# A change to a kernel

A Trainium2 kernel in raw Bass. Each change is traced through the code before it is run; then its result is given, and at the end why.

## The inputs

From the reference program:

~~~python
D_MODEL = 2048
BATCH = 1
SEQ = 256
DEPTH = 1
N_BRANCH = 4
BRANCH_WIDTH = D_MODEL // 4
LRU_WIDTH = BRANCH_WIDTH
LRU_BLOCKS = 8
LRU_BLOCK_DIM = LRU_WIDTH // LRU_BLOCKS
LRU_CONV = 4
LRU_C = 8.0
POOL_WIDTH = BRANCH_WIDTH
POOL_WINDOWS = (2, 4, 8, 16)
POOL_GROUPS = 4
POOL_GROUP_DIM = POOL_WIDTH // POOL_GROUPS
SCONV_WIDTH = BRANCH_WIDTH
SCONV_K = 3
ATTN_HEADS = 8
HEAD_DIM = BRANCH_WIDTH // ATTN_HEADS
ATTN_WIDTH = ATTN_HEADS * HEAD_DIM
Q_BLOCK = 128
D_FF = 4 * D_MODEL
EPS = 1e-6
IN_SIZES = (LRU_WIDTH, POOL_WIDTH, 3 * SCONV_WIDTH, 3 * ATTN_WIDTH, ATTN_HEADS, N_BRANCH * D_MODEL)
N_IN = sum(IN_SIZES)
HEAD_DIM_2 = 64
A_HEADS = 8
A_WIDTH = A_HEADS * HEAD_DIM_2
DILATED_PAIRS = ((128, 1), (512, 4), (2048, 16))
B_WIDTH = 512
CONV_WIDTH = 31
C_Q_HEADS = 16
C_KV_HEADS = 2
C_WIDTH = C_Q_HEADS * HEAD_DIM_2
C_WINDOW = 128
MIX_WIDTH = A_WIDTH + B_WIDTH + C_WIDTH
IN_WIDTH = sum(IN_WIDTHS)
D_FF_2 = -(-(8 * D_MODEL) // (3 * 256)) * 256
BLOCK = 128
def setup_inputs(seed=0):
    out = dict(first_inputs(seed))
    for name, value in second_inputs(seed + 1).items():
        if name != "x":
            out[name + "_2"] = value
    return out
def setup_inputs(seed=0):
    import zlib
    import numpy as np
    out = dict(_drawn_inputs(seed))
    spreads = {}
    factors = {'lru_br': 8.0,
     'lru_bi': 8.0,
     'q_norm_g': 4.522,
     'k_norm_g': 4.631,
     'norm1_g_2': 8.0,
     'a_q_g_2': 8.0,
     'a_k_g_2': 8.0,
     'conv_b_2': 26.001,
     'conv_ln_g_2': 45.395,
     'conv_ln_b_2': 43.936,
     'c_q_g_2': 8.0,
     'c_k_g_2': 8.0,
     'c_sinks_2': 129.716,
     'norm2_g_2': 6.291}
    for name, (base, spread) in spreads.items():
        noise = np.random.default_rng([zlib.crc32(name.encode()), seed]).standard_normal(out[name].shape)
        drawn = base * np.exp(spread * noise) if base else spread * noise
        out[name] = __import__('jax').numpy.asarray(drawn.astype(out[name].dtype))
    for name, factor in factors.items():
        out[name] = (out[name] * factor).astype(out[name].dtype)
    return out
~~~

## The kernel

This version passes the check below. Parts that the changes do not touch are left out, as marked.

~~~python
from contextlib import ExitStack
import numpy as np
import concourse.bass as bass
from concourse import mybir
F32 = mybir.dt.float32
F32R = mybir.dt.float32r
I32 = mybir.dt.int32
ALU = mybir.AluOpType
ACT = mybir.ActivationFunctionType
AX = mybir.AxisListType
P = 128
T = 256
MT = T // P
D = 2048
KT = D // P
NW = 512
# ... lines 17 to 22 left out
CT = W // P
NB = 4
HEADS = 8
HD = 64
# ... lines 27 to 42 left out
NPAR = 50
B_QG, B_KG, B_FB, B_SINK = 0, 64, 128, 136
NBC = 152
READERS = (
# ... lines 47 to 50 left out
    + "AAAAAAAA"
    + "DDDD" * 3
# ... lines 53 to 67 stand in the diff
        sem = lambda name: ctx.enter_context(nc.semaphore(name))
        base = -(-nc.sbuf_base // 32) * 32
        room = (nc.sbuf_usable_end - base) // KB - 1
        ctx.enter_context(nc.sbuf_tensor("arena", [P, room * 256], F32))
        def at(name, kb, shape, dtype=F32):
            return nc.alloc_sbuf_tensor_at(name, shape, dtype, offset=base + int(kb * KB))
# ... lines 74 to 76 left out
        opA_hi = at("opA_hi", 64, [P, KT, T], F32R)
        opA_lo = at("opA_lo", 80, [P, KT, T], F32R)
        opB_hi = at("opB_hi", 96, [P, KT, T], F32R)
        opB_lo = at("opB_lo", 112, [P, KT, T], F32R)
        xres = at("xres", 128, [P, MT, D])
        stage = at("stage", 144, [P, MT, NW])
        gainB = at("gainB", 148, [P, D])
# ... lines 84 to 86 left out
        ident = at("ident", c0, [P, P])
# ... lines 88 to 98 left out
        c1 = c0 + 8.25
# ... lines 100 to 110 left out
        negmax, rowsum, rinv = small(16), small(16), small(16)
# ... lines 112 to 131 left out
        q_aug = at("q_aug", c1 + 31, [P, MT * HEADS, AUG])
        k_aug = at("k_aug", c1 + 35.25, [P, MT * HEADS, AUG])
        c2 = c1 + 39.5
        assert c2 <= room, (c2, room)
# ... lines 136 to 143 stand in the diff
        u_sb = at("u_sb", 156, [P, MT, W])
        sig_sb = at("sig_sb", 160, [P, MT, W])
        tap_ring = at("tap_ring", 156, [P, 2, CT, T])
        y2T = at("y2T", c1 + 24.5, [P, CT, T])
        hT = at("hT", c1, [P, CT, CP + T])
# ... lines 149 to 156 left out
        win_mask = at("win_mask", c1 + 34.5, [P, T])
        dil_mask = at("dil_mask", c1 + 35.5, [P, T])
# ... lines 159 to 162 left out
        near = at("near", c1 + 39.5, [P, P])
        far = at("far", c1 + 40, [P, P])
        assert c1 + 40.5 <= room, (c1, room)
        k_tok = at("k_tok", 156, [P, MT, W])
        kdT = at("kdT", 160, [P, CT, T])
# ... lines 168 to 175 stand in the diff
        negmax2, rowsum2, rinv2, sink_e = [stat2(k) for k in range(4)]
        nsink = smalls2[:, 192:208]
# ... lines 178 to 186 left out
        turned = sem("turned")
        op_hi = sem("op_hi")
        op_lo = sem("op_lo")
        staged = sem("staged")
        x_in = [sem(f"x_in{j}") for j in range(UN)]
# ... lines 192 to 212 left out
        y_hi, y_lo = sem("y_hi"), sem("y_lo")
        f_split, f_mm, f_tok, f_abs, f_exp, f_log, f_cum, cum_mm = [
# ... lines 215 to 223 stand in the diff
            sem("h2_" + n) for n in ("sq", "sum", "root", "scaled")]
        glu_ready, conv_dve = sem("glu_ready"), sem("conv_dve")
# ... lines 226 to 228 left out
        mix_hi, conf_hi, conf_lo = sem("mix_hi"), sem("conf_hi"), sem("conf_lo")
        masks_raw, mults_ready, masks_ready = sem("masks_raw"), sem("mults_ready"), sem("masks_ready")
        sink_arg, sink_exp = sem("sink_arg"), sem("sink_exp")
# ... lines 232 to 242 left out
            def done(self, ins):
                self.need(self.mark(ins))
# ... lines 245 to 254 left out
        def load_unit(eng, group, j, w, kt, col, cols=NW):
# ... lines 256 to 260 left out
        def hi_unit(eng, group, j, cols=NW):
# ... lines 262 to 267 left out
        def lo_unit(eng, group, j, cols=NW):
# ... lines 269 to 273 left out
        def unit_products(eng, group, j, pair, hi, lo, kt, first, last, cols=NW, mid=None):
            s = j % SPL
            for half in range(HV):
# ... lines 277 to 288 left out
                for i in tiles:
                    for m in range(MT):
                        mm = eng.matmul(acc[:, pair, m, 0:cols], hi[:, kt + i, m * P:(m + 1) * P], wlo[:, s, i, 0:cols],
                                        start=False, stop=last and i == UK - 1)
            mm.then_inc(units_used, 1)
        def pair_free(eng, run, i=0, runs_a=0, runs_d=0):
# ... lines 295 to 299 left out
            eng.wait_ge(read_act if who == "A" else read_dve, count * MT + (i * (step * MT) if step else 0))
        def turn(eng, src, before):
            for m in range(MT):
                if not (isinstance(before, int) and before == 0):
                    eng.wait_ge(op_lo, before + m - 1)
                for c in range(CT):
                    tr = eng.transpose(tp[:, m, c * P:(c + 1) * P], src(m, c), ident[:, :])
# ... lines 307 to 313 stand in the diff
            for m in range(MT):
                eng.wait_ge(op_hi, before + m + 1)
                eng.tensor_tensor(lo[:, kt:kt + CT, m * P:(m + 1) * P],
                                  tp[:, m].rearrange("p (c t) -> p c t", c=CT),
                                  hi[:, kt:kt + CT, m * P:(m + 1) * P].bitcast(F32),
                                  ALU.subtract).then_inc(op_lo, 1)
# ... lines 320 to 325 stand in the diff
        LOOP2_RUNS, LOOP2_UNITS = 12, 12 * UN
        OUT2 = ([(k, n + m, k == K_CONV, k == K_WIN0) for n in (0, 2) for k in (K_CONV, K_WIN0) for m in range(2)]
                + [(k, n, True, True) for k in (K_WIN1, K_DIL) for n in range(UN)])
# ... lines 329 to 341 stand in the diff
                self.scores, self.probs, self.probsT = bufs
                self.negmax, self.rowsum, self.rinv = stats
                self.mask, self.sinks = masks, sinks
                self.first = set_ * len(GROUPS)
# ... lines 346 to 348 left out
        attentions = [Attention(
            0, lambda h: qT[0:AUG, h, :], lambda h: kT[0:AUG, h, :], lambda h, kt: v_sb[:, kt, h * HD:(h + 1) * HD],
            lambda tile: tp[:, tile], (scores, probs, probsT), (negmax, rowsum, rinv), mask)]
        def windowed(a):
# ... lines 353 to 364 stand in the diff
        TURNS2 = {15: ("q10", 0, q_tok[:, 0], 0), 16: ("q11", 0, q_tok[:, 0], 1),
                  24: ("q20", 2, q_tok[:, 1], 0), 25: ("q21", 2, q_tok[:, 1], 1),
                  32: ("k30", 4, k_tok, 0), 33: ("k31", 4, k_tok, 1)}
# ... lines 368 to 386 stand in the diff
                for r, name in ((R_CONV, "lru_conv_w"), (R_SC, "sconv_w"), (R_CONV2, "conv_w_2")):
                    w = t[name][0]
                    sp.dma_start(rows_par[r:r + w.shape[0], :], w).then_inc(rows_in, 16)
                for r, name in ((R_CONVB, "lru_conv_b"), (R_BR, "lru_br"), (R_BI, "lru_bi"), (R_LAM, "lru_lambda"),
                                (R_PSCALE, "pool_scale"), (R_CONV2B, "conv_b_2"), (R_LNG, "conv_ln_g_2"),
                                (R_LNB, "conv_ln_b_2")):
                    sp.dma_start(rows_par[r:r + 1, :], t[name]).then_inc(rows_in, 16)
                for r, name in ((R_AQG, "a_q_g_2"), (R_CQG, "c_q_g_2"), (R_AKG, "a_k_g_2"), (R_CKG, "c_k_g_2")):
                    sp.dma_start(rows_par[r:r + 1, :].rearrange("p (h d) -> p h d", d=HD),
                                 t[name].unsqueeze(1).to_broadcast([1, W // HD, HD])).then_inc(rows_in, 16)
            def broadcast_load():
                sp.dma_start(f_raw[:, :, :], w_in[:, :, IN_F:IN_GATE]).then_inc(f_in, 16)
                for c, name in ((B_QG, "q_norm_g"), (B_KG, "k_norm_g"), (B_FB, "forget_b"), (B_SINK, "c_sinks_2")):
                    n = t[name].shape[1]
                    sp.dma_start(bcast[:, c:c + n], t[name][0].partition_broadcast(P)).then_inc(bc_in, 16)
            def group_weights_load():
                sp.wait_ge(pads, 2)
                for dst, name in ((wr_sb, "lru_wr"), (wi_sb, "lru_wi")):
                    for b in range(2):
                        sp.dma_start(dst[b * HD:(b + 1) * HD, :, b * HD:(b + 1) * HD],
# ... lines 407 to 421 stand in the diff
            for k in range(NB):
                load_unit(sp, G_GATE0 + NB, k, w_br, CT * k, 0)
# ... lines 424 to 475 left out
        def _(pool):
# ... lines 477 to 560 left out
            n0 = own.mark(pool.memset(win_mask[:, :], 0.0))
# ... lines 562 to 577 left out
            pool.tensor_tensor(dil_mask[:, 0:P], near[:, :], far[:, :], ALU.add).then_inc(masks_ready, 1)
            pool.wait_ge(read_act, readers_before(R_HEAD2 + 2, "A") * MT)
            pool.tensor_tensor(stage[:, :, :], u_sb[:, :, :], sig_sb[:, :, :], ALU.mult).then_inc(glu_ready, 1)
# ... lines 581 to 587 stand in the diff
            def evac(run, out, func=ACT.Copy, done=None, cols=NW):
                act.wait_ge(units_used, UN * (run + 1) if done is None else done)
                for m in range(MT):
                    act.activation(out(m), acc[:, run % 2, m, 0:cols], func, scale=rstd[:, m:m + 1]).then_inc(read_act, 1)
            def relu_evac(run, done):
                evac(run, lambda m: stage[:, m, :], ACT.Relu, done)
            def side_copy(n, out):
                act.wait_ge(side_turned, n + 1)
                rows = out.shape[0]
                act.activation(out, tp[0:rows, n % 2].rearrange("p (c t) -> p c t", c=CT), ACT.Copy).then_inc(side_read, 1)
# ... lines 598 to 600 left out
            def norm_squares(norm, n):
                act.wait_ge(x_in[n], 32)
# ... lines 603 to 612 left out
                act.activation(hroot[:, :], hsum[:, :], ACT.Sqrt).then_inc(head_root, 1)
            def exps(a, g):
# ... lines 615 to 642 stand in the diff
                hi_unit(act, 0, j)
                if j:
                    turned_hi(act, T_XN + j * MT, opA_hi, j * CT)
                norm_squares(0, j)
            norm_root(0)
            def side(s):
                if s == 3:
                    act.wait_ge(f_in, 16)
                    act.activation(f_hi[:, :, :], f_raw[:, :, :], ACT.Copy).then_inc(f_split, 1)
# ... lines 652 to 732 left out
                if s in (40, 44):
                    k = (s - 36) // 4
# ... lines 735 to 741 stand in the diff
                    hi_unit(act, g, j)
                    side(g * UN + j)
            def merged_hi(c):
                turned_hi(act, T_MERGED + c * MT, opA_hi, c * CT)
                act.dma_start(xres[:, :, chunk(c)],
                              t["x"][0].rearrange("(m p) d -> p m d", p=P)[:, :, chunk(c)]).then_inc(x_back[c], 16)
                if c == 0:
                    act.dma_start(gainB[:, :], t["norm_mlp_g"][0].partition_broadcast(P)).then_inc(gain_in[0], 16)
# ... lines 750 to 789 left out
            for i in range(3):
                for r in range(2 * UN):
                    g = i * 8 + (G_DLOOP + r)
                    for j in range(UN):
# ... lines 794 to 797 left out
                        if up >= 0 and j == 2:
                            before = T_HID + (up if r == 0 else UN + up) * MT
# ... lines 800 to 814 left out
            def tp_copy(name, out, scale=1.0):
                b, n = tp_use(name)
                act.wait_ge(tp_full[b], n + 1)
                act.activation(out, tp[:, b].rearrange("p (c t) -> p c t", c=CT), ACT.Copy,
                               scale=scale).then_inc(tp_free[b], 1)
# ... lines 820 to 822 left out
            def head2_squares(n):
                run, src, _, width = NORMS2[n]
                act.wait_ge(read_act, readers_before(R_HEAD2 + run + 1, "A") * MT)
# ... lines 826 to 837 stand in the diff
            def side2(s):
# ... lines 839 to 880 left out
                if 10 <= s < 9 + len(TAPS_ACT):
                    for k in range(TAPS_ACT[s - 10], TAPS_ACT[s - 9]):
                        e = k - TAPS_ACT[0]
                        if e == 0:
                            for b in range(2):
                                act.wait_ge(tp_free[b], 1)
                            act.wait_ge(pads2, 1)
                        if e >= 2:
                            act.wait_ge(tap_added, max(1, e - 2))
# ... lines 890 to 897 stand in the diff
                    r = s // UN - 1
# ... lines 899 to 902 left out
                    evac2(r, EVAC2[r], ACT.Sigmoid if r == 1 else ACT.Copy)
# ... lines 904 to 911 stand in the diff
                    n = s - 46
# ... lines 913 to 937 left out
            for i in range(2):
                for r in range(LOOP2_RUNS):
                    for j in range(UN):
# ... lines 941 to 944 left out
                        if r % 2 == 0 and 1 <= c <= CH2_LOOP and j == 2:
                            before = T_HID2 + (CH2_FIRST + c - 1) * MT
                            turned_hi(act, i * (CH2_LOOP * MT) + before, opA_hi, (c - 1) * CT)
        @block.tensor
        def _(pe):
# ... lines 950 to 956 left out
            def side_turn(n, blocks):
# ... lines 958 to 961 left out
                for c, b in enumerate(blocks):
                    w = b.shape[1]
                    tr = pe.transpose(tp[0:w, n % 2, c * P:(c + 1) * P], b, ident[:, :])
# ... lines 965 to 971 left out
            def lru_products(w):
                for c in range(CT):
                    mm = pe.matmul(sd[:, c // 2, (c % 2) * T:(c % 2 + 1) * T], w[:, c, :], lru_u[:, c, :],
                                   start=True, stop=True)
                mm.then_inc(lru_mm, 1)
            def qk(a, g):
                tile, heads = GROUPS[g]
                width = (tile + 1) * P
                if a.first + g:
                    pe.wait_ge(s_ready, a.first + g)
                for i, h in enumerate(heads):
                    mm = pe.matmul(sd[:, 0, i * width:(i + 1) * width], a.q(h)[:, tile * P:(tile + 1) * P],
# ... lines 984 to 1013 stand in the diff
                    for c in range(CT):
                        tr = pe.transpose(sd[:, 0, c * NPAR:(c + 1) * NPAR], rows_par[0:NPAR, c * P:(c + 1) * P],
                                          ident[0:NPAR, 0:NPAR])
                    tr.then_inc(par_turned, 1)
                if s == 3:
                    pe.wait_ge(f_split, 2)
                    for kt in range(KT):
# ... lines 1021 to 1023 left out
                        mm = pe.matmul(o, f_hi[:, kt, :], opA_lo[:, kt, :], start=False, stop=kt == KT - 1)
                    mm.then_inc(f_mm, 1)
                if s == 4:
                    pe.wait_ge(f_rows, 1)
                    for m in range(MT):
                        tr = pe.transpose(sd[:, 1, T + m * HEADS:T + (m + 1) * HEADS], f_heads[0:HEADS, m * P:(m + 1) * P],
# ... lines 1030 to 1056 left out
                if s == 24:
                    pe.wait_ge(pooled, CT)
                    pe.wait_ge(g_ready, CT)
                    for c in range(CT):
                        mm = pe.matmul(sd[:, c // 2, (c % 2) * T:(c % 2 + 1) * T], pw_sb[:, c, :],
                                       xpT[:, c, PP:], start=True, stop=True)
                    mm.then_inc(pool_mm, 1)
# ... lines 1064 to 1067 left out
                    pe.wait_ge(aug_done, 2)
                    aug_turn(12 + 2 * (s - 33), k_aug, s - 33)
# ... lines 1070 to 1078 stand in the diff
                turn(pe, lambda m, c: x_gained[:, m, j * NW + c * P:j * NW + (c + 1) * P], T_XN + j * MT)
            def xn_ready(j, before=T_XN):
                pe.wait_ge(op_lo, before + (j + 1) * MT)
# ... lines 1082 to 1159 left out
            def tp_turn(name, blocks):
                b, n = tp_use(name)
                if n:
                    pe.wait_ge(tp_free[b], n)
                for c, x in enumerate(blocks):
                    tr = pe.transpose(tp[:, b, c * P:(c + 1) * P], x, ident[:, :])
                tr.then_inc(tp_full[b], 1)
            def tp_read(name):
                b, n = tp_use(name)
# ... lines 1169 to 1177 stand in the diff
            def qk_wait(a):
                names = {1: ("k1", "k1"), 2: ("q20", "q21"), 3: ("k30", "k31")}[a.set]
                return lambda tile: tp_read(names[tile])
            def pv_wait(a):
                def wait(g):
                    tile = GROUPS[g][0]
                    pe.wait_ge(tp_free[0], tp_use(f"o{a.set}{tile}")[1])
                    if a.set == 3:
                        pe.wait_ge(read_act, readers_before(R_HEAD2 + len(HEAD2), "A") * MT)
                return wait
            def side2(s):
# ... lines 1189 to 1199 left out
                if s == 23:
                    pe.wait_ge(conv_dve, 1)
                    for m in range(MT):
                        tp_turn(f"y{m}", [yT[:, c, m * P:(m + 1) * P] for c in range(CT)])
# ... lines 1204 to 1211 stand in the diff
                    stage_operand(s - 45, T_XN4 + (s - 45) * MT, (25 + s - 45) * MT)
# ... lines 1213 to 1220 stand in the diff
                for j in range(UN):
                    if r == 0:
# ... lines 1223 to 1228 left out
            for u, (kt, n, first, last) in enumerate(OUT2):
                run = R_OUT2 + (u - UN if u >= 2 * UN else n)
                if first:
                    pair_free(pe, run)
# ... lines 1233 to 1239 stand in the diff
            def hidden_turn(before, run, i=0):
                pe.wait_ge(read_dve, i * (2 * CH2_LOOP * MT) + readers_before(run + 1, "D") * MT)
                turn(pe, lambda m, b: stage[:, m, b * P:(b + 1) * P], before)
# ... lines 1243 to 1262 left out
            for i in range(2):
                for r in range(LOOP2_RUNS):
                    pairs = r < 2 * CH2_LOOP
                    c = r // 2
                    before = T_HID2 + CH2_FIRST * MT
# ... lines 1268 to 1277 left out
        def _(dve):
# ... lines 1279 to 1335 left out
            def score_step(a, g):
                tile, heads = GROUPS[g]
                width, n, c = (tile + 1) * P, len(heads), first_column(g)
                dve.wait_ge(qk_done, a.first + g + 1)
                if a.first + g:
                    dve.wait_ge(p_ready, a.cols + c)
                s_view = a.scores[:, :].rearrange("p (h k) -> p h k", k=width)
                dve.tensor_tensor(s_view, sd[:, 0, :].rearrange("p (h k) -> p h k", k=width),
# ... lines 1344 to 1378 stand in the diff
                    dve.tensor_tensor(f_lo[:, :, :], f_raw[:, :, :], f_hi[:, :, :].bitcast(F32), ALU.subtract).then_inc(f_split, 1)
                    dve.wait_ge(bc_in, 4 * 16)
# ... lines 1381 to 1461 left out
                if s == 28:
                    dve.wait_ge(y_hi, 1 + CT)
                    for c in range(CT):
                        dve.scalar_tensor_tensor(opB_lo[:, CT + c, :], sd[:, c // 2, (c % 2) * T:(c % 2 + 1) * T],
                                                 par[:, c, R_PSCALE:R_PSCALE + 1],
                                                 opB_hi[:, CT + c, :].bitcast(F32), ALU.mult, ALU.subtract).then_inc(y_lo, 1)
# ... lines 1468 to 1471 left out
                if s == 32:
                    dve.wait_ge(y_hi, 2 + CT)
# ... lines 1474 to 1481 stand in the diff
                dve.wait_ge(read_act, i * (NB * MT) + gates_before)
                if k:
                    before = k - 1 if k > 1 else 0
                    if k > 1 or not isinstance(i, int) or i:
                        dve.wait_ge(merged_ready, i * (NB - 1) + before)
# ... lines 1487 to 1586 left out
            def product_taps(k0, k1):
                for k in range(k0, k1):
# ... lines 1589 to 1594 left out
                    before = tap_ring[:, 0] if e == 1 else y2T[:, :, :]
                    dve.tensor_tensor(y2T[:, :, :], before, tap_ring[:, e % 2], ALU.add).then_inc(tap_added, 1)
# ... lines 1597 to 1600 left out
            def head2_heads(n):
                _, src, _, width = NORMS2[n]
# ... lines 1603 to 1614 stand in the diff
                if s == 0:
                    add_to_x(R_DLAST + 3, 3, (G_DLAST + 4) * UN)
# ... lines 1617 to 1646 left out
                if s in (13, 17, 21, 25, 29):
                    n = (s - 13) // 4
                    _, width, heads, stat = head2_heads(n)
# ... lines 1650 to 1653 left out
                if s in (15, 19, 23, 27, 31):
                    n = (s - 15) // 4
                    x, width, heads, stat = head2_heads(n)
# ... lines 1657 to 1662 left out
                if s == 26:
                    for name in ("y0", "y1"):
                        b, n = tp_use(name)
                        dve.wait_ge(tp_free[b], n + 1)
# ... lines 1667 to 1669 left out
                    dve.tensor_scalar(bn_var[:, :].unsqueeze(2), bn2[:, :, 1:2], EPS, None, ALU.add).then_inc(ln_var, 1)
                if s == 28:
                    dve.wait_ge(ln_root, 1)
                    own.done(dve.reciprocal(bn_inv[:, :], bn_root[:, :]))
                    for m in range(MT):
                        dve.tensor_scalar(y_tok[:, m, :], y_tok[:, m, :], bn2[:, m, 0:1], bn_inv[:, m:m + 1],
                                          ALU.subtract, ALU.mult).then_inc(ln_done, 1)
                if s == 31:
# ... lines 1678 to 1687 stand in the diff
                    n = (35, 36, 39, 40).index(s)
                    add_to_x(R_OUT2 + n, n, G_OUT2 * UN + s - 32)
# ... lines 1690 to 1693 left out
                    mean_square(3)
                    inverse_rms(3)
# ... lines 1696 to 1703 stand in the diff
                dve.wait_ge(units_used, done)
                dve.wait_ge(read_act, i * (CH2_LOOP * MT) + readers_before(run, "A") * MT)
                for m in range(MT):
                    dve.scalar_tensor_tensor(stage[:, m, :], acc[:, run % 2, m, :], rstd[:, m:m + 1], silu_gate[:, m, :],
# ... lines 1708 to 1727 left out
            for i in range(2):
                for r in range(LOOP2_RUNS):
                    c = r // 2
                    for j in range(UN):
# ... lines 1732 to 1740 left out
                        if j == 2 and r % 2 == 0 and 1 <= c <= CH2_LOOP:
                            before = T_HID2 + (CH2_FIRST + c - 1) * MT
# ... lines 1743 to 1757 left out
~~~

## The check

Each version is built for the chip and then run in the instruction-level simulator with its race detector on. The run must end, and the outputs must be finite and agree with the reference within bounds. A version can fail by a data race, a semaphore race, a deadlock, NaN or inf, wrong values, a read of memory that it has not written, or a refusal by the build. The simulator fills memory that was never written with NaN and refuses most reads of bytes that still belong to an earlier tile.

## Change 1, to the kernel above

~~~diff
--- before.py
+++ after.py
@@ -53,15 +53,16 @@
     + "AD" * 3 + "DDDD"
     + ("AD" * 4 + "DDDD") * 2
 )
-GROUPS = [(0, (0, 2, 4, 6)), (0, (1, 3, 5, 7)), (1, (0, 2)), (1, (4, 6)), (1, (1, 3)), (1, (5, 7))]
+GROUPS = [(0, (0, 2, 4, 6)), (0, (1, 3, 5, 7)), (1, (0, 2)), (1, (1, 3)), (1, (4, 6)), (1, (5, 7))]
 K_DIL, K_CONV, K_WIN0, K_WIN1 = 0, 4, 8, 12
 CH2_LOOP = 4
 CH2_FIRST = FF2 // NW - 2 * CH2_LOOP
 def readers_before(run, who):
     return READERS[:run].count(who)
-def blocks_of(group):
-    tile, heads = group
-    return [(h, kt) for h in heads for kt in range(tile + 1)]
+def pair_blocks(pair):
+    tile, heads = GROUPS[2 * pair]
+    return [(h + odd, kt, odd, i * (tile + 1) + kt)
+            for i, h in enumerate(heads) for kt in range(tile + 1) for odd in range(2)]
 def build(nc, t, out):
     ctx = ExitStack()
     with ctx:
@@ -136,8 +137,8 @@
         qT = at("qT", c1, [P, HEADS, T])
         kT = at("kT", c1 + 8, [P, HEADS, T])
         scores = at("scores", c1 + 16, [P, NW])
-        probs = at("probs", c1 + 18, [P, 2, NW])
-        probsT = at("probsT", c1 + 22, [P, NW])
+        probs = [at("probs_a", c1 + 18, [P, NW]), at("probs_b", c1 + 20, [P, NW]), at("probs_c", c1 + 26, [P, NW])]
+        probsT = [at("probsT_a", c1 + 22, [P, NW]), at("probsT_b", c1 + 24, [P, NW])]
         acc = ctx.enter_context(nc.psum_tensor("acc", [P, 2, MT, NW], F32))
         tp = ctx.enter_context(nc.psum_tensor("tp", [P, 2, NW], F32))
         sd = ctx.enter_context(nc.psum_tensor("sd", [P, 2, NW], F32))
@@ -168,8 +169,9 @@
         vd_sb = at("vd_sb", 164, [P, MT, W])
         squares2 = at("squares2", 168, [P, MT, W])
         scores2 = at("scores2", 148, [P, NW])
-        probs2 = at("probs2", 150, [P, 2, NW])
-        probsT2 = at("probsT2", 154, [P, NW])
+        probs2 = [at("probs2_a", 150, [P, NW]), at("probs2_b", 152, [P, NW]), at("probs2_c", 64, [P, NW]),
+                  at("probs3_c", c1 + 18.5, [P, NW])]
+        probsT2 = [at("probsT2_a", 154, [P, NW]), at("probsT2_b", c1 + 30.5, [P, NW])]
         gain2 = at("gain2", c1, [P, D])
         silu_gate = at("silu_gate", 156, [P, MT, NW])
         stat2 = lambda k: smalls2[:, k * 48:(k + 1) * 48].rearrange("p (s c) -> p s c", s=3)
@@ -215,9 +217,8 @@
             sem("f_" + n) for n in ("split", "mm", "tok", "abs", "exp", "log", "cum", "cumm")]
         head_sq, head_sum, head_root, head_scaled, aug_done = [
             sem("head_" + n) for n in ("sq", "sum", "root", "scaled", "aug")]
-        qk_done, s_ready, max_ready, p_ready, p_turned, pT_ready, pv_done = [
-            sem("at_" + n) for n in ("qk", "s", "max", "p", "turn", "pT", "pv")]
-        o_ready = sem("o_ready")
+        qk_done, s_ready, max_ready, p_ready, p_scaled, p_turned, pT_ready, pv_done = [
+            sem("at_" + n) for n in ("qk", "s", "max", "p", "scaled", "turn", "pT", "pv")]
         tp_full = [sem(f"tp_full{b}") for b in range(2)]
         tp_free = [sem(f"tp_free{b}") for b in range(2)]
         h2_sq, h2_sum, h2_root, h2_scaled = [
@@ -307,7 +308,7 @@
                 tr.then_inc(turned, 1)
         def turned_hi(eng, before, hi, kt):
             for m in range(MT):
-                eng.wait_ge(turned, before + m + 1)
+                eng.wait_ge(turned, turns(before) + m + 1)
                 eng.activation(hi[:, kt:kt + CT, m * P:(m + 1) * P],
                                tp[:, m].rearrange("p (c t) -> p c t", c=CT), ACT.Copy).then_inc(op_hi, 1)
         def turned_lo(eng, before, hi, lo, kt):
@@ -320,6 +321,8 @@
         G_GATE0, G_LOOP, G_OUT, G_UP0, G_DLOOP, G_DLAST = 8, 13, 28, 32, 36, 60
         R_GATE0, R_LOOP, R_OUT, R_UP0, R_DLOOP, R_DLAST = 8, 16, 40, 44, 48, 72
         T_XN, T_YD, T_MERGED, T_XN2, T_HID, T_XN3 = 0, 8, 10, 18, 26, 58
+        def turns(before):
+            return before if before <= T_YD else before - MT
         G_HEAD2, G_OUT2, G_PAIR0, G_LOOP2 = 64, 72, 76, 85
         R_HEAD2, R_OUT2, R_PAIR0, R_DOWN0, R_LOOP2 = 76, 84, 96, 102, 106
         T_XN4, T_HID2 = 66, 74
@@ -329,13 +332,13 @@
         TAPS_DVE = [0, 1, 2, 2, 3, 4, 5, 6, 7, 8, 9, 10, 11, 13]
         TAPS_ACT = [13, 14, 16, 17, 18, 19, 20, 22, 24, 26, 28, 29, 30, CONV_TAPS]
         TP0 = ["h0", "y0"] + [f"o{a}{m}" for a in (1, 2, 3) for m in range(MT)]
-        TP1 = ["h1", "q10", "q11", "k1", "y1", "q20", "q21", "n0", "q30", "n1", "q31", "mix10", "mix11",
-               "k30", "k31", "mix20", "mix21", "mix30", "mix31"]
+        TP1 = ["h1", "q10", "q11", "k1", "y1", "q20", "q21", "n0", "q30", "n1", "q31",
+               "k30", "k31"]
         def tp_use(name):
             b = int(name in TP1)
             return b, (TP0, TP1)[b].index(name)
         A0 = [35, 20, 26, 33]
-        LAST_MIX = 43
+        OUT_STEP = [12, 12, 12, 11]
         class Attention:
             def __init__(self, set_, q, k, v, out, bufs, stats, masks, sinks=None):
                 self.set, self.q, self.k, self.v, self.out = set_, q, k, v, out
@@ -353,12 +356,12 @@
             return Attention(
                 a, lambda h: pair_of(q2T[:, a - 1], h), lambda h: kwT[(h % 2) * HD:(h % 2 + 1) * HD, a - 1, :],
                 lambda h, kt: kv_tok[:, kt, P + (a - 1) * HD:P + a * HD], lambda tile: tp[:, 0],
-                (scores2, probs2, probsT2), [x[:, a - 1] for x in (negmax2, rowsum2, rinv2)], win_mask,
+                (scores2, probs2[:3], probsT2), [x[:, a - 1] for x in (negmax2, rowsum2, rinv2)], win_mask,
                 (nsink[:, (a - 1) * HEADS:a * HEADS], sink_e[:, a - 1]))
         attentions += [windowed(1), windowed(2), Attention(
             3, lambda h: pair_of(q2T[:, 0], h), lambda h: pair_of(kdT, h),
             lambda h, kt: vd_sb[:, kt, h * HD:(h + 1) * HD], lambda tile: tp[:, 0],
-            (scores2, probs2, probsT2), [x[:, 2] for x in (negmax2, rowsum2, rinv2)], dil_mask)]
+            (scores2, probs2[:2] + probs2[3:], probsT2), [x[:, 2] for x in (negmax2, rowsum2, rinv2)], dil_mask)]
         NORMS2 = [(HEAD2.index(I2_CQ0), q_tok[:, 0], R_CQG, W), (HEAD2.index(I2_CKV), kv_tok[:, :, 0:P], R_CKG, P),
                   (HEAD2.index(I2_CQ1), q_tok[:, 1], R_CQG, W), (HEAD2.index(I2_AQ), q_tok[:, 0], R_AQG, W),
                   (HEAD2.index(I2_AK), k_tok[:, :, :], R_AKG, W)]
@@ -368,19 +371,15 @@
         MID_TURNS2 = {29: ("q30", 3, q_tok[:, 0], 0), 30: ("q31", 3, q_tok[:, 0], 1)}
         TURNED2 = {15: q2T[:, 0], 16: q2T[:, 0], 24: q2T[:, 1], 25: q2T[:, 1], 29: q2T[:, 0], 30: q2T[:, 0],
                    32: kdT, 33: kdT}
-        MIX2 = {30: ("mix10", 1, 0), 31: ("mix11", 1, 1), 36: ("mix20", 2, 0), 37: ("mix21", 2, 1),
-                41: ("mix30", 3, 0)}
         MIX_KT = {1: K_WIN0, 2: K_WIN1, 3: K_DIL}
-        def sink_step(a, tile):
-            return (a - 1) * MT + tile + 1
+        def pairs_before(a, tile):
+            return a.first // 2 + (1 if tile == 0 else 3)
         def first_column(g):
             return sum(len(heads) for _, heads in GROUPS[:g])
         def head2_cols(col):
             return 2 * P if col == I2_CKV else NW
         def chunk(n, width=NW):
             return slice(n * width, (n + 1) * width) if isinstance(n, int) else bass.ds(n * width, width)
-        def head_view(x):
-            return x.rearrange("p (a b d) -> p b a d", b=2, d=HD)
         @block.sync
         def _(sp):
             def rows_load():
@@ -407,15 +406,16 @@
                                      t[name][0, b::2].rearrange("h i j -> i h j")).then_inc(sw_in, 16)
                 sp.dma_start(pw_sb[:, :, :], t["pool_w"][0].rearrange("g i j -> i g j")).then_inc(sw_in, 16)
             for j in range(UN):
-                sp.dma_start(gainB[:, chunk(j)], t["norm_mix_g"][0, chunk(j)].partition_broadcast(P)).then_inc(x_in[j], 16)
                 sp.dma_start(xres[:, :, chunk(j)],
                              t["x"][0].rearrange("(m p) d -> p m d", p=P)[:, :, chunk(j)]).then_inc(x_in[j], 16)
+                sp.dma_start(gainB[:, chunk(j)], t["norm_mix_g"][0, chunk(j)].partition_broadcast(P)).then_inc(x_in[j], 16)
                 load_unit(sp, 0, j, w_in, UK * j, HEAD1[0])
-                if j < 3:
-                    (rows_load, broadcast_load, group_weights_load)[j]()
+            rows_load()
             for r, col in enumerate(HEAD1[1:]):
                 for j in range(UN):
                     load_unit(sp, r + 1, j, w_in, UK * j, col)
+                    if r == 0 and j < 2:
+                        (broadcast_load, group_weights_load)[j]()
             for k in range(NB):
                 for j in range(UN):
                     load_unit(sp, G_GATE0 + k, j, w_in, UK * j, IN_GATE + k * D)
@@ -581,7 +581,7 @@
             pool.wait_ge(gain_in[2], 16)
             for n in range(UN):
                 if n:
-                    pool.wait_ge(turned, T_XN4 + n * MT)
+                    pool.wait_ge(turned, turns(T_XN4) + n * MT)
                 gained(R_OUT2 + 2 * UN + n, n, gain2)
         @block.scalar
         def _(act):
@@ -615,28 +615,38 @@
                 tile, heads = GROUPS[g]
                 width = (tile + 1) * P
                 act.wait_ge(max_ready, a.first + g + 1)
-                if a.first + g >= 2:
-                    act.wait_ge(p_turned, a.first + g - 1)
+                if a.first + g >= 3:
+                    act.wait_ge(p_turned, a.first + g - 2)
                 for i, h in enumerate(heads):
                     c = first_column(g) + i
-                    act.activation(a.probs[:, g % 2, i * width:(i + 1) * width], a.scores[:, i * width:(i + 1) * width],
+                    act.activation(a.probs[g % 3][:, i * width:(i + 1) * width], a.scores[:, i * width:(i + 1) * width],
                                    ACT.Exp, bias=a.negmax[:, c:c + 1], accum_out=a.rowsum[:, c:c + 1]).then_inc(p_ready, 1)
+                if a.sinks:
+                    c = first_column(g)
+                    e = a.sinks[1][:, c:c + len(heads)]
+                    act.wait_ge(sink_arg, a.first - len(GROUPS) + g + 1)
+                    act.activation(e, e, ACT.Exp).then_inc(sink_exp, 1)
             def copy_probsT(a, g):
                 act.wait_ge(p_turned, a.first + g + 1)
-                if a.first + g:
-                    act.wait_ge(pv_done, a.first + g)
-                act.activation(a.probsT[:, :], sd[:, 1, :], ACT.Copy).then_inc(pT_ready, 1)
+                if a.first + g >= 2:
+                    act.wait_ge(pv_done, (a.first + g) // 2)
+                act.activation(a.probsT[g % 2][:, :], sd[:, 1, :], ACT.Copy).then_inc(pT_ready, 1)
+            def mixed_hi(a, tile, hi, kt, done):
+                act.wait_ge(pv_done, pairs_before(a, tile))
+                act.activation(hi[:, kt:kt + CT, tile * P:(tile + 1) * P],
+                               a.out(tile).rearrange("p (c t) -> p c t", c=CT), ACT.Copy).then_inc(done, 1)
             def attention_side(a, s):
                 s = s - A0[a.set]
                 if 2 <= s < 2 + len(GROUPS):
                     exps(a, s - 2)
-                if 4 <= s < 4 + len(GROUPS):
-                    copy_probsT(a, s - 4)
-                if a.sinks and s in (5, 9):
-                    tile = int(s == 9)
-                    act.wait_ge(sink_arg, sink_step(a.set, tile))
-                    e = a.sinks[1][:, tile * HEADS:(tile + 1) * HEADS]
-                    act.activation(e, e, ACT.Exp).then_inc(sink_exp, 1)
+                if 5 <= s < 5 + len(GROUPS):
+                    copy_probsT(a, s - 5)
+                if s in (8, OUT_STEP[a.set]):
+                    tile = int(s != 8)
+                    if a.set:
+                        mixed_hi(a, tile, opA_hi, MIX_KT[a.set], mix_hi)
+                    else:
+                        mixed_hi(a, tile, opB_hi, 3 * CT, op_hi)
             for j in range(UN):
                 if j == 0:
                     turned_hi(act, T_XN, opA_hi, 0)
@@ -735,7 +745,6 @@
                     evac(R_GATE0 + k, lambda m: gates[:, k, m, :], ACT.Sigmoid)
                 if s == 48:
                     evac(R_GATE0 + 3, lambda m: gates[:, 3, m, :], ACT.Sigmoid)
-                    turned_hi(act, T_YD, opB_hi, 3 * CT)
             side(3)
             for g in range(1, G_LOOP):
                 for j in range(UN):
@@ -826,12 +835,6 @@
                 if n:
                     act.wait_ge(h2_sum, n)
                 act.activation(squares2[:, :, 0:width], src, ACT.Square).then_inc(h2_sq, 1)
-            def mix_turned_hi(name, a, m):
-                b, n = tp_use(name)
-                act.wait_ge(tp_full[b], n + 1)
-                kt = MIX_KT[a]
-                act.activation(opA_hi[:, kt:kt + CT, m * P:(m + 1) * P], tp[:, b].rearrange("p (c t) -> p c t", c=CT),
-                               ACT.Copy).then_inc(mix_hi, 1)
             EVAC2 = [lambda m: u_sb[:, m, :], lambda m: sig_sb[:, m, :], lambda m: q_tok[:, 0, m, :],
                      lambda m: kv_tok[:, m, :], lambda m: q_tok[:, 1, m, :], lambda m: q_tok[:, 0, m, :],
                      lambda m: k_tok[:, m, :], lambda m: vd_sb[:, m, :]]
@@ -890,8 +893,6 @@
                         for c in range(CT):
                             act.activation(tap_ring[:, e % 2, c, :], hT[:, c, k:k + T], ACT.Copy,
                                            scale=par[:, c, R_CONV2 + k:R_CONV2 + k + 1]).then_inc(tap_made, 1)
-                if s - 2 in MIX2:
-                    mix_turned_hi(*MIX2[s - 2])
                 for a in attentions[1:]:
                     attention_side(a, s)
                 if s % UN == 0 and 0 < s <= 8 * UN:
@@ -904,8 +905,6 @@
                     for n in range(len(NORMS2)):
                         if NORMS2[n][0] == r:
                             head2_squares(n)
-                if s == LAST_MIX + 1:
-                    mix_turned_hi("mix31", 3, 1)
                 if 47 <= s <= 50:
                     turned_hi(act, T_XN4 + (s - 47) * MT, opB_hi, (s - 47) * CT)
                 if 46 <= s <= 49:
@@ -984,30 +983,33 @@
                                    a.k(h)[:, 0:width], start=True, stop=True)
                 mm.then_inc(qk_done, 1)
             def turn_probs(a, g):
-                pe.wait_ge(p_ready, a.cols + first_column(g) + len(GROUPS[g][1]))
+                pe.wait_ge(p_scaled, a.first + g + 1)
                 if a.first + g:
                     pe.wait_ge(pT_ready, a.first + g)
                 for b in range(CT):
-                    tr = pe.transpose(sd[:, 1, b * P:(b + 1) * P], a.probs[:, g % 2, b * P:(b + 1) * P], ident[:, :])
+                    tr = pe.transpose(sd[:, 1, b * P:(b + 1) * P], a.probs[g % 3][:, b * P:(b + 1) * P], ident[:, :])
                 tr.then_inc(p_turned, 1)
-            def pv(a, g):
-                tile = GROUPS[g][0]
-                pe.wait_ge(pT_ready, a.first + g + 1)
-                for b, (h, kt) in enumerate(blocks_of(GROUPS[g])):
-                    mm = pe.matmul(a.out(tile)[:, h * HD:(h + 1) * HD], a.probsT[:, b * P:(b + 1) * P],
-                                   a.v(h, kt), start=kt == 0, stop=kt == tile)
+            def pv(a, pair):
+                tile = GROUPS[2 * pair][0]
+                pe.wait_ge(pT_ready, a.first + 2 * pair + 2)
+                for h, kt, odd, b in pair_blocks(pair):
+                    o = a.out(tile)[odd * HD:(odd + 1) * HD, h // 2 * P:(h // 2 + 1) * P]
+                    mm = pe.matmul(o, a.v(h, kt), a.probsT[odd][:, b * P:(b + 1) * P], start=kt == 0, stop=kt == tile)
                 mm.then_inc(pv_done, 1)
             def attention_side(a, s, qk_wait, pv_wait):
                 s = s - A0[a.set]
                 if 0 <= s < len(GROUPS):
                     qk_wait(GROUPS[s][0])
                     qk(a, s)
+                if s in (6, 8) or s == 10 and a.set < 3:
+                    pv_wait(s - 6)
+                    pv(a, (s - 6) // 2)
+            def attention_mid(a, s):
+                s = s - A0[a.set]
                 if 4 <= s < 4 + len(GROUPS):
-                    pv_wait(s - 4)
-                    pv(a, s - 4)
-            def attention_mid(a, s):
-                if 3 <= s - A0[a.set] < 3 + len(GROUPS):
-                    turn_probs(a, s - A0[a.set] - 3)
+                    turn_probs(a, s - 4)
+                if s == 10 and a.set == 3:
+                    pv(a, 2)
             def side(s):
                 if s == 2:
                     pe.wait_ge(rows_in, 15 * 16)
@@ -1070,9 +1072,6 @@
                 attention_side(attentions[0], s,
                                lambda tile: pe.wait_ge(side_read, 14 + 2 * tile),
                                lambda g: pe.wait_ge(side_read, 16))
-                if s == 47:
-                    pe.wait_ge(o_ready, MT)
-                    turn(pe, lambda m, c: stage[:, m, c * P:(c + 1) * P], T_YD)
             pe.wait_ge(consts, 4)
             def xn_turn(j):
                 pe.wait_ge(xg_done, j + 1)
@@ -1169,9 +1168,6 @@
                 pe.wait_ge(tp_free[b], n + 1)
             def quarters(x):
                 return [x[:, c * P:(c + 1) * P] for c in range(CT)]
-            def mix_turn(name, a, m):
-                tp_read(f"o{a}{m}")
-                tp_turn(name, quarters(stage[:, m, :]))
             def qk_turn(name, norm, src, m):
                 pe.wait_ge(h2_scaled, norm + 1)
                 tp_turn(name, quarters(src[:, m, :]))
@@ -1204,8 +1200,6 @@
                 if s in (28, 29):
                     pe.wait_ge(ln_done, s - 27)
                     tp_turn(f"n{s - 28}", quarters(y_tok[:, s - 28, :]))
-                if s in MIX2:
-                    mix_turn(*MIX2[s])
                 for a in attentions[1:]:
                     attention_side(a, s, qk_wait(a), pv_wait(a))
                 if 45 <= s < 49:
@@ -1213,8 +1207,6 @@
             def mid2(s):
                 if s in MID_TURNS2:
                     qk_turn(*MID_TURNS2[s])
-                if s == LAST_MIX:
-                    mix_turn("mix31", 3, 1)
                 for a in attentions[1:]:
                     attention_mid(a, s)
             for r, col in enumerate(HEAD2):
@@ -1233,7 +1225,7 @@
                 if kt == K_CONV:
                     pe.wait_ge(conf_lo, 1)
                 else:
-                    tp_read({K_WIN0: "mix11", K_WIN1: "mix21", K_DIL: "mix31"}[kt])
+                    tp_read({K_WIN0: "o11", K_WIN1: "o21", K_DIL: "o31"}[kt])
                 unit_products(pe, G_OUT2 + u // UN, u % UN, run % 2, opA_hi, opA_lo, kt, first, last,
                               mid=lambda: mid2(8 * UN + u))
                 side2(8 * UN + u)
@@ -1344,35 +1336,49 @@
                                   a.mask[:, T - width:T].unsqueeze(1).to_broadcast([P, n, width]), ALU.add).then_inc(s_ready, 1)
                 dve.wait_ge(s_ready, a.first + g + 1)
                 top = dve.tensor_reduce(a.negmax[:, c:c + n], s_view, AX.X, ALU.max, negate=True)
+                if not a.sinks:
+                    top.then_inc(max_ready, 1)
+                    return
+                own.done(top)
+                h = heads[0] % 2 * (HEADS // 2) + heads[0] // 2
+                floor = a.sinks[0][:, h:h + n]
+                dve.tensor_tensor(a.negmax[:, c:c + n], a.negmax[:, c:c + n], floor, ALU.min).then_inc(max_ready, 1)
+                dve.wait_ge(max_ready, a.first + g + 1)
+                dve.tensor_tensor(a.sinks[1][:, c:c + n], a.negmax[:, c:c + n], floor, ALU.subtract).then_inc(sink_arg, 1)
+            def scale_probs(a, g):
+                tile, heads = GROUPS[g]
+                width, n, c = (tile + 1) * P, len(heads), first_column(g)
+                cols = slice(c, c + n)
+                dve.wait_ge(p_ready, a.cols + c + n)
                 if a.sinks:
-                    own.done(top)
-                    h = c % HEADS
-                    top = dve.tensor_tensor(a.negmax[:, c:c + n], a.negmax[:, c:c + n], a.sinks[0][:, h:h + n], ALU.min)
-                top.then_inc(max_ready, 1)
-            def normalise(a, tile):
-                cols = slice(tile * HEADS, (tile + 1) * HEADS)
-                dve.wait_ge(pv_done, a.first + (2 if tile == 0 else len(GROUPS)))
-                if a.sinks:
-                    dve.wait_ge(sink_exp, sink_step(a.set, tile))
+                    dve.wait_ge(sink_exp, a.first - len(GROUPS) + g + 1)
                     own.done(dve.tensor_tensor(a.rowsum[:, cols], a.rowsum[:, cols], a.sinks[1][:, cols], ALU.add))
                 own.done(dve.reciprocal(a.rinv[:, cols], a.rowsum[:, cols]))
-                r = a.rinv[:, cols].rearrange("p (b a) -> p b a", b=2).unsqueeze(3).to_broadcast([P, 2, HEADS // 2, HD])
-                dve.tensor_tensor(head_view(stage[:, tile, :]), head_view(a.out(tile)), r, ALU.mult).then_inc(
-                    tp_free[0] if a.set else o_ready, 1)
+                p = a.probs[g % 3][:, :].rearrange("p (h k) -> p h k", k=width)
+                dve.tensor_tensor(p, p, a.rinv[:, cols].unsqueeze(2).to_broadcast([P, n, width]),
+                                  ALU.mult).then_inc(p_scaled, 1)
+            def mixed_lo(a, tile, hi, lo, kt):
+                k, tokens = slice(kt, kt + CT), slice(tile * P, (tile + 1) * P)
+                if a.set:
+                    dve.wait_ge(mix_hi, (a.set - 1) * MT + tile + 1)
+                else:
+                    dve.wait_ge(op_hi, T_YD + tile + 1)
+                dve.tensor_tensor(lo[:, k, tokens], a.out(tile).rearrange("p (c t) -> p c t", c=CT),
+                                  hi[:, k, tokens].bitcast(F32), ALU.subtract).then_inc(
+                    tp_free[0] if a.set else op_lo, 1)
             def attention_first(a, s):
                 if 2 <= s - A0[a.set] < 2 + len(GROUPS):
                     score_step(a, s - A0[a.set] - 2)
             def attention_side(a, s):
                 s = s - A0[a.set]
-                if a.sinks and s in (4, 8):
-                    tile = int(s == 8)
-                    cols = slice(tile * HEADS, (tile + 1) * HEADS)
-                    dve.wait_ge(max_ready, a.first + (len(GROUPS) if tile else 2))
-                    dve.tensor_tensor(a.sinks[1][:, cols], a.negmax[:, cols], a.sinks[0], ALU.subtract).then_inc(sink_arg, 1)
-                if s == 7:
-                    normalise(a, 0)
-                if s == 11 and a.set < 3:
-                    normalise(a, 1)
+                if 3 <= s < 3 + len(GROUPS):
+                    scale_probs(a, s - 3)
+                if s in (8, OUT_STEP[a.set]):
+                    tile = int(s != 8)
+                    if a.set:
+                        mixed_lo(a, tile, opA_hi, opA_lo, MIX_KT[a.set])
+                    else:
+                        mixed_lo(a, tile, opB_hi, opB_lo, 3 * CT)
             def side(s):
                 if s == 3:
                     dve.wait_ge(f_split, 1)
@@ -1474,8 +1480,6 @@
                     dve.tensor_tensor(opB_lo[:, 2 * CT:3 * CT, :], lru_z[:, :, :], opB_hi[:, 2 * CT:3 * CT, :].bitcast(F32),
                                       ALU.subtract).then_inc(y_lo, 1)
                 attention_side(attentions[0], s)
-                if s == 48:
-                    turned_lo(dve, T_YD, opB_hi, opB_lo, 3 * CT)
             def branch_part(n, k, run, done, i=0):
                 dve.wait_ge(units_used, done)
                 gates_before = (readers_before(R_GATE0, "A") + k + 1) * MT
@@ -1603,12 +1607,6 @@
                 heads = width // HD
                 stat = lambda x: x[:, 0:MT * heads].rearrange("p (m h) -> p m h", m=MT)
                 return src.rearrange("p m (h d) -> p m h d", d=HD), width, heads, stat
-            def mix_turned_lo(name, a, m):
-                b, n = tp_use(name)
-                kt, tokens = MIX_KT[a], slice(m * P, (m + 1) * P)
-                dve.wait_ge(mix_hi, [x for x in TP1 if x.startswith("mix")].index(name) + 1)
-                dve.tensor_tensor(opA_lo[:, kt:kt + CT, tokens], tp[:, b].rearrange("p (c t) -> p c t", c=CT),
-                                  opA_hi[:, kt:kt + CT, tokens].bitcast(F32), ALU.subtract).then_inc(tp_free[b], 1)
             def side2(s):
                 for a in attentions[1:]:
                     attention_side(a, s)
@@ -1678,10 +1676,6 @@
                     dve.wait_ge(conf_hi, 1)
                     dve.tensor_tensor(opA_lo[:, K_CONV:K_CONV + CT, :], silT[:, :, :],
                                       opA_hi[:, K_CONV:K_CONV + CT, :].bitcast(F32), ALU.subtract).then_inc(conf_lo, 1)
-                if s - 2 in MIX2:
-                    mix_turned_lo(*MIX2[s - 2])
-                if s == LAST_MIX + 1:
-                    mix_turned_lo("mix31", 3, 1)
                 if 47 <= s <= 50:
                     turned_lo(dve, T_XN4 + (s - 47) * MT, opB_hi, opB_lo, (s - 47) * CT)
                 if s in (35, 36, 39, 40):
@@ -1696,8 +1690,6 @@
             for u in range(12 * UN):
                 for a in attentions[1:]:
                     attention_first(a, u)
-                if u == LAST_MIX + 1:
-                    normalise(attentions[3], 1)
                 lo_unit(dve, G_HEAD2 + u // UN, u % UN, head2_cols(HEAD2[u // UN]) if u < 8 * UN else NW)
                 side2(u)
             def hidden(run, done, i=0):
~~~

### Trace

1. Hunks in order.
 - `GROUPS` swaps groups 3 and 4; `pair_blocks` replaces `blocks_of`.
 - SBUF: three `probs` and two `probsT` tensors at c1+18..28; layer 2 adds 64..66, c1+18.5..20.5 and c1+30.5..32.5.
 - Semaphores: `p_scaled` in, `o_ready` out, `turns()` for `turned`.
 - TP1 loses the mix names; `OUT_STEP` replaces `LAST_MIX`; probs lists are passed to the sets.
 - SP: x before gainB, `rows_load` after four units, two other loads later.
 - Pool: one `turned` wait. ACT: `exps`, `copy_probsT`, `mixed_hi`. PE: `turn_probs`, `pv` by pairs, output turns removed, `tp_read("o..")`.
 - DVE: sinks per group, `scale_probs`, `mixed_lo`; `normalise` removed.

2. Group order. Pair 1 is groups 2 and 3, (0,2) and (1,3); pair 2 is (4,6) and (5,7). For pair 1, `i * (tile + 1) + kt` gives b = 0,1 for h=0 and 2,3 for h=2. The exp writes `i*width` with width 256, so block 2i+kt matches. Group parity equals `odd`, and `copy_probsT` writes `probsT[g % 2]`. Tile 0: four heads, b = 0..3. Correct.

3. Product. `pe.matmul(o, a.v(h, kt), a.probsT[odd][...])` computes v.T @ probsT: [64 dims, 128 tokens]. It lands on partitions `odd*64..`, columns `h//2*128`. Does that equal a transposed operand? Channel (h//2)*128 + (h%2)*64 + d = 64h + d, with h+odd as the head. Yes, and `mixed_hi` reads it as `(c t)`. An output starting at partition 64 with M=64 is an allowed column position.

4. Written bits. For tile 1 the order is h even kt0 start, h odd kt0 start, even kt1, odd kt1. Two groups are open in one bank. The Trainium skill's PSUM page says `first_mm` clears bank × written quadrants, and groups in different quadrants are independent. Even heads use quadrants 0-1, odd heads 2-3. The next head starts after both finish. Closed.

5. Normalisation. `scale_probs` waits `p_ready >= a.cols + c + n`, so all rowsums of the group exist. Reciprocal is followed by `own.done`, then the in-place product at [P,n,width], n*width = 512 both ways. Both inputs start at partition 0. PE waits `p_scaled >= a.first+g+1`. Scaling rows by query before the transpose equals scaling the output. Closed.

6. Sinks. `nsink` was used with h = c % 8 under order 0,2,4,6,1,3,5,7. New index: heads (1,3) give 4, (4,6) give 2, (5,7) give 6; same order. `sink_arg` rises once per group over 12 groups; the wait `a.first - 6 + g + 1` is 1..6 for set 1, 7..12 for set 2. `sink_exp` matches. `negmax` is waited by `own.done(top)` and by `max_ready`.

7. Probs ring. Group G writes slot g%3 after `p_turned >= G-2`, i.e. group G-3 turned. First is divisible by 3, so slots continue across sets. G=3 waits 1; G=12 waits 10. In set 3, slot c is another tensor. ProbsT: G waits `pv_done >= G//2`; G=2 waits 1 (pair 0), G=12 waits 6, G=23 waits 11, whose pair covers groups 20 and 21. All reuses are covered.

8. Bank sd[1]: `turn_probs` waits `pT_ready >= G`, so ACT has read G-1. Bank sd[0] remains guarded by `s_ready`. `scores2` is guarded by `p_ready`.

9. Does the schedule cycle? Relative to A0: qk at 0, score and exp at 2, scale at 3, turn in mid 4, copy at 5, each plus g; pv at 6, 8, 10. PE mid 4+g waits the copy of g-1 at ACT 4+g, which waits the turn in mid 3+g. PV at 6 waits the copy of g=1 at ACT 6. PV at 8 in sets 1 to 3 waits `tp_free[0]` from DVE 8, which needs ACT 8 and pv at 6. No edge points back. Set 0 writes another bank for tile 1.

10. Set boundaries: o20 needs `tp_free[0] >= 4` at PE 32; `mixed_lo` for o11 is at DVE 32, needing ACT 32 and `pv_done >= 6` from PE 30. o30 needs 6 at PE 39; o21 is freed at 38. Set 3's last pv is in mid 43, waiting `pT_ready` 24 from ACT 43, which needs the turn in mid 42. Then ACT and DVE 44 supply `tp_read("o31")`, value 8, before OUT2 unit 12 at step 44. `hi_unit(44)` and `lo_unit(44)` do not need that product. Closed.

11. TP1 order: y1 23, q20 24, q21 25, n0 28, q30 mid 29, n1 side 29, q31 mid 30, k30 32, k31 33. This is the list order.

12. `turned`: the set 0 turn is gone, so 8 increments precede merged. `turns(10)` = 8, so the merged wait is 9 for m=0. Pool's XN4 wait is converted too. `op_hi` and `op_lo` keep counts 9 and 10 through `mixed_hi` and `mixed_lo`, so `turn(..., T_MERGED)` waiting `op_lo >= 9` and 10 still protects each tp bank. Other `turned` waits, if any, are in left-out lines.

13. Earlier operand writes: set 1 now writes opA kt 8..11 at step 28, inside head2. Does head2 read opA? XN4 is written to opB while OUT2 reads opA, hidden goes to opA, and conf_lo already writes opA_lo at step 31. This points to head2 reading opB, though the defining line is left out. `probs2_c` at 64..66 lies on opA_hi kt 0,1. Its last read is mid 35, and K_DIL is written at ACT 41 by the engine that had waited for later `p_turned` values. Ordered.

14. Other new SBUF bytes. c1+24..28 ends before q_aug at c1+31. c1+18.5..20.5 lies beyond gain2 (c1..c1+8) and before y2T at c1+24.5; c1+30.5..32.5 lies between y2T's end at 28.5 and win_mask at 34.5. The remaining tensors of c1 are left out; so is anything lying on opB kt 12..15 at step 43.

15. SP. `x_in` totals 32 either way and `norm_squares` waits 32. Row loads number 3+8+4 = 15, matching `15 * 16`. Does `broadcast_load` after unit 4 block side(3)? Unit 4's slot depends on a unit no later than 3, converted before side(3). The unprinted body of `load_unit` limits this to a likely close.

16. Removed stage writes: `o_ready`, the stage turns and all mix names go together; printed code holds no orphan wait. ACT reads tp before DVE through `mix_hi` or `op_hi`, so the banks see no concurrent readers.

17. Weighing: no printed fault. The riskiest access is PE rewriting tp bank 0 for tile 1 while tile 0 is being drained, closed by `pe.wait_ge(tp_free[0], tp_use(...)[1])` against the increment in `mixed_lo`. Residual risk is the unseen aliasing in c1. The forecast is a pass.

Verdict before the run: it passes the check (chance of passing: 77 in 100).

### Result

The version passed the check. It also gave the right result on a Trainium2 chip.

## Why change 1 passed

A near version deadlocked:

~~~text
DeadlockException: Deadlock detected!
simulate(): machine quiescent with 52 timeline(s) still parked — deadlock:
  core 0 I-1140: parked on SemWait { wait: SyncWait { sync_type: semaphore, id: 108, ant_name: Some("read_dve"), wait_mode: sem_ge_imm, wait_value: Some(6), wait_reg: None }, receive_overhead_ns: 35 }
  core 0 I-1614: parked on SemWait { wait: SyncWait { sync_type: semaphore, id: 182, ant_name: Some("at_turn"), wait_mode: sem_ge_imm, wait_value: Some(2), wait_reg: None }, receive_overhead_ns: 8 }
[cut]
~~~

From that version to this one:

~~~diff
--- before.py
+++ after.py
@@ -138,5 +138,5 @@
         kT = at("kT", c1 + 8, [P, HEADS, T])
         scores = at("scores", c1 + 16, [P, NW])
-        probs = at("probs", c1 + 18, [P, 2, NW])
+        probs = [at("probs_a", c1 + 18, [P, NW]), at("probs_b", c1 + 20, [P, NW]), at("probs_c", c1 + 26, [P, NW])]
         probsT = [at("probsT_a", c1 + 22, [P, NW]), at("probsT_b", c1 + 24, [P, NW])]
         acc = ctx.enter_context(nc.psum_tensor("acc", [P, 2, MT, NW], F32))
@@ -170,5 +170,6 @@
         squares2 = at("squares2", 168, [P, MT, W])
         scores2 = at("scores2", 148, [P, NW])
-        probs2 = at("probs2", 150, [P, 2, NW])
+        probs2 = [at("probs2_a", 150, [P, NW]), at("probs2_b", 152, [P, NW]), at("probs2_c", 64, [P, NW]),
+                  at("probs3_c", c1 + 18.5, [P, NW])]
         probsT2 = [at("probsT2_a", 154, [P, NW]), at("probsT2_b", c1 + 30.5, [P, NW])]
         gain2 = at("gain2", c1, [P, D])
@@ -356,10 +357,10 @@
                 a, lambda h: pair_of(q2T[:, a - 1], h), lambda h: kwT[(h % 2) * HD:(h % 2 + 1) * HD, a - 1, :],
                 lambda h, kt: kv_tok[:, kt, P + (a - 1) * HD:P + a * HD], lambda tile: tp[:, 0],
-                (scores2, probs2, probsT2), [x[:, a - 1] for x in (negmax2, rowsum2, rinv2)], win_mask,
+                (scores2, probs2[:3], probsT2), [x[:, a - 1] for x in (negmax2, rowsum2, rinv2)], win_mask,
                 (nsink[:, (a - 1) * HEADS:a * HEADS], sink_e[:, a - 1]))
         attentions += [windowed(1), windowed(2), Attention(
             3, lambda h: pair_of(q2T[:, 0], h), lambda h: pair_of(kdT, h),
             lambda h, kt: vd_sb[:, kt, h * HD:(h + 1) * HD], lambda tile: tp[:, 0],
-            (scores2, probs2, probsT2), [x[:, 2] for x in (negmax2, rowsum2, rinv2)], dil_mask)]
+            (scores2, probs2[:2] + probs2[3:], probsT2), [x[:, 2] for x in (negmax2, rowsum2, rinv2)], dil_mask)]
         NORMS2 = [(HEAD2.index(I2_CQ0), q_tok[:, 0], R_CQG, W), (HEAD2.index(I2_CKV), kv_tok[:, :, 0:P], R_CKG, P),
                   (HEAD2.index(I2_CQ1), q_tok[:, 1], R_CQG, W), (HEAD2.index(I2_AQ), q_tok[:, 0], R_AQG, W),
@@ -615,9 +616,9 @@
                 width = (tile + 1) * P
                 act.wait_ge(max_ready, a.first + g + 1)
-                if a.first + g >= 2:
-                    act.wait_ge(p_turned, a.first + g - 1)
+                if a.first + g >= 3:
+                    act.wait_ge(p_turned, a.first + g - 2)
                 for i, h in enumerate(heads):
                     c = first_column(g) + i
-                    act.activation(a.probs[:, g % 2, i * width:(i + 1) * width], a.scores[:, i * width:(i + 1) * width],
+                    act.activation(a.probs[g % 3][:, i * width:(i + 1) * width], a.scores[:, i * width:(i + 1) * width],
                                    ACT.Exp, bias=a.negmax[:, c:c + 1], accum_out=a.rowsum[:, c:c + 1]).then_inc(p_ready, 1)
                 if a.sinks:
@@ -987,5 +988,5 @@
                     pe.wait_ge(pT_ready, a.first + g)
                 for b in range(CT):
-                    tr = pe.transpose(sd[:, 1, b * P:(b + 1) * P], a.probs[:, g % 2, b * P:(b + 1) * P], ident[:, :])
+                    tr = pe.transpose(sd[:, 1, b * P:(b + 1) * P], a.probs[g % 3][:, b * P:(b + 1) * P], ident[:, :])
                 tr.then_inc(p_turned, 1)
             def pv(a, pair):
@@ -1354,5 +1355,5 @@
                     own.done(dve.tensor_tensor(a.rowsum[:, cols], a.rowsum[:, cols], a.sinks[1][:, cols], ALU.add))
                 own.done(dve.reciprocal(a.rinv[:, cols], a.rowsum[:, cols]))
-                p = a.probs[:, g % 2, :].rearrange("p (h k) -> p h k", k=width)
+                p = a.probs[g % 3][:, :].rearrange("p (h k) -> p h k", k=width)
                 dve.tensor_tensor(p, p, a.rinv[:, cols].unsqueeze(2).to_broadcast([P, n, width]),
                                   ALU.mult).then_inc(p_scaled, 1)
~~~

The easiest place to break is the ACT order inside one step. `attention_side` issues `exps(a, s - 2)` before `copy_probsT(a, s - 5)`, so exps of group 3 stands ahead of the copy of group 0.

With two probs buffers, the near version's exps of group 3 waited `p_turned` >= 2, the turn of group 1. That turn waits `pT_ready` >= 1, through `pe.wait_ge(pT_ready, a.first + g)`. This is the copy of group 0, queued on ACT behind the waiting exps. ACT and PE wait for each other.

The message fits: I-1614 is parked on `at_turn` at value 2. It is likely this exps wait, since the copy of group 1 waits the same value but comes later on ACT. The `read_dve` >= 6 wait is likely downstream.

This version has three buffers and waits `act.wait_ge(p_turned, a.first + g - 2)`. Group 3 needs only turn 0, which has no `pT_ready` wait. In general exps of G needs the turn of G-3, which needs the copy of G-4, issued at least one ACT step earlier. Reuse stays safe: slot G mod 3 was last read by the turn of G-3. The rule comes from the code: an in-order queue must not wait on work that depends on a later entry of that queue.

The trace in hindsight. The safety of reuse was decided in step 7 ("G=3 waits 1; G=12 waits 10"), and the recount agrees. Step 9 followed turn, copy and pv but left out the edge from exps at ACT 2+g to the turn of g-3 in PE mid 1+g, so "No edge points back" was reached without the one edge that the near version closes into a cycle. Step 17 named the tp bank 0 rewrite as the riskiest access instead of this wait. Steps 13, 14 and 15 rested on left-out lines: which operand head2 reads, the tensors at c1, and the body of `load_unit`. The passing run settles those for this build.

To carry over. When a kernel adds a stage between a producer and the reader that frees its buffer, list each engine's issue order within a step and check that no wait for a free buffer depends on an instruction queued later on the same engine; count the buffers from that distance.
